# A change to a kernel

A Trainium2 kernel in Tile. Each change is traced through the code before it is run; then its result is given, and at the end why.

## The inputs

From the reference program:

~~~python
D_MODEL = 1024
BATCH = 1
SEQ = 1024
DEPTH = 2
DEC_BATCH = 8
DEC_SEQ = 1
PAST_LEN = 8192
PAGE_SIZE = 128
N_MIXERS = 2
EXPAND = 2
D_INNER = EXPAND * D_MODEL
A_EXPAND_RATIO = 128
A_HEADS = D_MODEL // A_EXPAND_RATIO
A_DK = A_EXPAND_RATIO
A_DV = D_INNER // A_HEADS
A_CHUNK = 64
B_CHUNK = 128
B_GROUPS = 8
B_DG = D_INNER // B_GROUPS
PLE_DIM = 256
N_A = (DEPTH + 1) // 2
N_B = DEPTH // 2
EPS = 1e-6
kernel_name = "hgrn2_chunkmlp_hybrid_step"
_drawn_inputs = setup_inputs
def setup_inputs(seed: int = 0) -> dict:
    key = jax.random.key(seed)
    ks = jax.random.split(key, 24)
    nrm = jax.random.normal
    f32 = jnp.float32
    return {
        "x_prompt": nrm(ks[0], (BATCH, SEQ, D_MODEL), f32),
        "x_sample": nrm(ks[1], (DEC_BATCH, DEC_SEQ, D_MODEL), f32),
        "state_hgrn": nrm(ks[2], (N_A, DEC_BATCH, A_HEADS, A_DK, A_DV), f32),
        "p_prompt": nrm(ks[3], (DEPTH, BATCH, SEQ, PLE_DIM), f32),
        "p_sample": nrm(ks[4], (DEPTH, DEC_BATCH, DEC_SEQ, PLE_DIM), f32),
        "norm_mix": 1.0 + 0.05 * nrm(ks[5], (DEPTH, D_MODEL), f32),
        "w_in_a": nrm(ks[6], (N_A, D_MODEL, 3 * D_INNER), f32) * D_MODEL ** -0.5,
        "lb_logits": nrm(ks[7], (N_A, A_HEADS * A_DK), f32),
        "gnorm_a": 1.0 + 0.05 * nrm(ks[8], (N_A, A_DV), f32),
        "w_out_a": nrm(ks[9], (N_A, D_INNER, D_MODEL), f32) * D_INNER ** -0.5,
        "w_in_b": nrm(ks[10], (N_B, D_MODEL, 3 * D_INNER), f32) * D_MODEL ** -0.5,
        "ln_v_g": 1.0 + 0.05 * nrm(ks[11], (N_B, D_INNER), f32),
        "ln_v_b": 0.02 * nrm(ks[12], (N_B, D_INNER), f32),
        "w_spatial": nrm(ks[13], (N_B, B_GROUPS, B_CHUNK, B_CHUNK), f32) * B_CHUNK ** -0.5,
        "b_spatial": 1.0 + 0.1 * nrm(ks[14], (N_B, B_GROUPS, B_CHUNK), f32),
        "w_out_b": nrm(ks[15], (N_B, D_INNER, D_MODEL), f32) * D_INNER ** -0.5,
        "norm_ple": 1.0 + 0.05 * nrm(ks[16], (DEPTH, D_MODEL), f32),
        "w_ple_gate": nrm(ks[17], (DEPTH, D_MODEL, D_MODEL), f32) * D_MODEL ** -0.5,
        "w_ple_proj": nrm(ks[18], (DEPTH, PLE_DIM, D_MODEL), f32) * PLE_DIM ** -0.5,
        "norm_final": 1.0 + 0.05 * nrm(ks[19], (D_MODEL,), f32),
    }
def setup_inputs(seed=0):
    import zlib
    import numpy as np
    out = dict(_drawn_inputs(seed))
    spreads = {}
    factors = {'ln_v_b': 2.907, 'norm_ple': 5.219}
    for name, (base, spread) in spreads.items():
        noise = np.random.default_rng([zlib.crc32(name.encode()), seed]).standard_normal(out[name].shape)
        drawn = base * np.exp(spread * noise) if base else spread * noise
        out[name] = __import__('jax').numpy.asarray(drawn.astype(out[name].dtype))
    for name, factor in factors.items():
        out[name] = (out[name] * factor).astype(out[name].dtype)
    return out
~~~

## The kernel

This version passes the check below. Parts that the changes do not touch are left out, as marked.

~~~python
from contextlib import ExitStack
import concourse.bass as bass
import concourse.tile as tile
from concourse import mybir
from concourse._compat import with_exitstack
F32 = mybir.dt.float32
F32R = mybir.dt.float32r
I32 = mybir.dt.int32
U8 = mybir.dt.uint8
AF = mybir.ActivationFunctionType
ALU = mybir.AluOpType
PSUM = bass.MemoryType.PSUM
DRAM = bass.MemoryType.DRAM
P = 128
D = 1024
KT = D // P
SEQ = 1024
NS = 8
T = SEQ + NS
DI = 2048
MI = DI // P
NH = 8
DV = 256
PD = 256
EPS = 1e-6
CLAMP = 2.0 ** -26
OFF = (0, 384, 768)
W = (384, 384, 264)
NT = (3, 3, 2)
CH = (0, 1, 2)
class Ticks:
    def __init__(self):
        self.now = 0
        self.procs = []
    def spawn(self, gen, delay=0):
        self.procs.append([self.now + delay, None, gen])
    def tick(self):
        self.now += 1
        for p in list(self.procs):
            self._run(p)
    def _run(self, p):
# ... lines 42 to 54 left out
def trunk_kernel(ctx, tc, xT, st, pT, nrm, wina, lbl, gna, wouta, winb, lng, lnb, lngr, lnbr,
# ... lines 56 to 58 left out
    V, A, G, PE = nc.vector, nc.scalar, nc.gpsimd, nc.tensor
    ctx.enter_context(tc.manual_schedule(engines={mybir.EngineType.PE}))
    tk = Ticks()
    def pool(stack, name, bufs=1, **kw):
        return stack.enter_context(tc.tile_pool(name=name, bufs=bufs, reuse_waits="tile", **kw))
    cp = pool(ctx, "const")
    dram = ctx.enter_context(tc.tile_pool(name="dram", bufs=1, space=DRAM))
    wp = pool(ctx, "wts", 2)
    pp = pool(ctx, "psum", space=PSUM)
    p2 = [None]
    ident = cp.tile([P, P], F32, name="ident")
    ones = cp.tile([P, P], F32, name="ones")
    g32 = cp.tile([P, 5, KT], F32, name="g32")
    oz_h = [dram.tile([P, MI, W[c]], F32, name=f"ozh{c}") for c in CH]
    oz_l = [dram.tile([P, MI, W[c]], F32, name=f"ozl{c}") for c in CH]
    ppd = [[dram.tile([P, T], F32, name=f"ppd{l}_{m}") for m in range(KT)] for l in range(2)]
    order = [("p", 0, 0)]
    for h in range(NH):
        order += [("a", 8 + h), ("a", h), ("a", 16 + 2 * h), ("a", 17 + 2 * h),
                  ("a", 32 + 2 * h), ("a", 33 + 2 * h)]
    order += [("p", 0, 1)]
    order += [("oa", m, f) for m in range(KT) for f in range(2)]
    order += [("g", 0, m) for m in range(KT)]
    order += [("b", MI + m) for m in range(MI)]
    for g in range(8):
        order += [("b", 2 * g), ("b", 2 * g + 1), ("b", 2 * MI + 2 * g), ("b", 2 * MI + 2 * g + 1)]
    order += [("p", 1, 0), ("p", 1, 1)]
    order += [("ob", m, f) for m in range(KT) for f in range(2)]
# ... lines 87 to 89 left out
    def load(n):
# ... lines 91 to 95 left out
        stg = wp.tile([P, 1024], F32, name="wstg")
        hi = wp.tile([P, 1024], F32R, name="whi")
        lo = wp.tile([P, 1024], F32R, name="wlo")
# ... lines 99 to 102 left out
    taken = [0]
    def take(*key):
        n = taken[0]
        assert order[n] == key, (order[n], key)
        load(n)
        load(n + 1)
        taken[0] += 1
        return loaded[n]
    def split(hi, lo, src, eng=V):
        A.copy(hi, src)
        eng.tensor_tensor(lo, src, hi.bitcast(F32), ALU.subtract)
    def mm3(ps, wh, wl, xh, xl, first, last):
        PE.matmul(ps, wh, xh, start=first, stop=False)
        PE.matmul(ps, wh, xl, start=False, stop=False)
        PE.matmul(ps, wl, xh, start=False, stop=last)
    def blk(t, j):
        return t[:, j * P:(j + 1) * P]
    def newton_rsqrt(sp, e, n):
        xh = sp.tile([P, n], F32, name=f"nr_x{n}", bufs=2)
        a = sp.tile([P, n], F32, name=f"nr_a{n}", bufs=2)
        y = sp.tile([P, n], F32, name=f"nr_y{n}", bufs=2)
        V.tensor_scalar(a.bitcast(I32), e.bitcast(I32), 1, None, ALU.logical_shift_right)
        V.tensor_scalar(xh, e, -0.5, None, ALU.mult)
        V.tensor_scalar(y.bitcast(I32), a.bitcast(I32), -1.0, float(0x5F3759DF), ALU.mult, ALU.add)
        for _ in range(3):
            if n == 1:
                V.scalar_tensor_tensor(a, y, xh, y, ALU.mult, ALU.mult)
            else:
                V.tensor_tensor(a, y, y, ALU.mult)
                V.tensor_tensor(a, a, xh, ALU.mult)
            V.scalar_tensor_tensor(y, a, 1.5, y, ALU.add, ALU.mult)
        return y
    def drain(fill=None, per=0):
        while tk.procs:
            for _ in range(per):
                if next(fill, None) is None:
                    fill, per = None, 0
                    break
            tk.tick()
    def accum_sq(sp, ssq, src, first, w, eng=G):
        if first:
            A.activation(ssq, src, AF.Square)
        else:
            sq = sp.tile([P, 384], F32, name="tmp", bufs=4)
            A.activation(sq[:, :w], src, AF.Square)
            eng.tensor_tensor(ssq, ssq, sq[:, :w], ALU.add)
    def norm_sum(sp, ssq, c):
        nt = NT[c]
        cols = nt + (c == 2)
        pss = pp.tile([P, 512], F32, name="pss", tag="po", bufs=1)
        e = sp.tile([P, 3], F32, name="rms_e", bufs=2)
        if c == 2:
            V.memset(e, 1.0)
        for i in range(cols):
            n = min(P, W[c] - i * P)
            PE.matmul(pss[:n, i:i + 1], ssq[:, i * P:i * P + n], ones[:, 0:1], start=True, stop=True)
        V.tensor_scalar(e[:, :nt], pss[:, :nt], D * EPS, None, ALU.add)
        if c == 2:
            V.tensor_scalar(e[:NS, 2:3], pss[:NS, 2:3], D * EPS, None, ALU.add)
        y = newton_rsqrt(sp, e, 3)
        dg = sp.tile([P, 384], F32, name="diag", bufs=1)
        for i in range(cols):
            n = min(P, W[c] - i * P)
            V.tensor_scalar(dg[:n, i * P:i * P + n], ident[:n, :n], y[:n, i:i + 1], None, ALU.mult)
        return dg
    def norm_bc(dg, c):
        pbc = p2[0].tile([P, 512], F32, name="pbc", tag="p2", bufs=2)
        for i in range(NT[c] + (c == 2)):
            n = min(P, W[c] - i * P)
            PE.matmul(pbc[:, i * P:i * P + n], ones[:n, :], dg[:n, i * P:i * P + n], start=True, stop=True)
        return pbc
    def norm_proc(sp, ssq, src, gi, hh, hl, c, d=(2, 2)):
        yield d[0]
        dg = norm_sum(sp, ssq, c)
        yield d[1]
        pbc = norm_bc(dg, c)
        w = W[c]
        for j in range(KT):
            t = sp.tile([P, 384], F32, name="tmp", bufs=4)
            V.scalar_tensor_tensor(t[:, :w], src(j), g32[:, gi, j:j + 1], pbc[:, :w], ALU.mult, ALU.mult)
            split(hh[:, j, :], hl[:, j, :], t[:, :w], V if j % 2 else G)
    def proj(wt, xh, xl, c):
        wh, wl = wt
        ps = pp.tile([P, 512], F32, name="ps_proj", tag="mm", bufs=3)
        for k in range(KT):
            mm3(ps[:, :W[c]], blk(wh, k), blk(wl, k), xh[:, k, :], xl[:, k, :], k == 0, k == KT - 1)
            if k == 3:
                tk.tick()
        return ps
    def load_p(ap, l):
        ph, pl = [], []
        for c in CH:
            stg = ap.tile([P, 2, 384], F32, name="pstg", bufs=2)
            nc.sync.dma_start(stg[:, :, :W[c]], pT[l][:, :, OFF[c]:OFF[c] + W[c]])
            a = ap.tile([P, 2, W[c]], F32R, name=f"ph{c}")
            b = ap.tile([P, 2, W[c]], F32R, name=f"pl{c}")
            split(a, b, stg[:, :, :W[c]])
            ph.append(a)
            pl.append(b)
        return ph, pl
    def pple(l, tp, ph, pl, half, stg):
        wh, wl = take("p", l, half)
        for c in CH:
            for mm in range(4):
                ps = pp.tile([P, 512], F32, name="ps_pple", tag="mm", bufs=3)
                for k in range(2):
                    b = 2 * mm + k
                    mm3(ps[:, :W[c]], blk(wh, b), blk(wl, b), ph[c][:, k, :], pl[c][:, k, :], k == 0, k == 1)
                t = tp.tile([P, 384], F32, name="pple_t", tag=stg[0], bufs=stg[1])
                A.copy(t[:, :W[c]], ps[:, :W[c]])
                nc.sync.dma_start(ppd[l][4 * half + mm][:, OFF[c]:OFF[c] + W[c]], t[:, :W[c]])
                yield 1
    def load_zt(zt, c, hf):
        G.dma_start(zt[c, hf][0], oz_h[c][:, 8 * hf:8 * hf + 8, :].bitcast(F32R))
        G.dma_start(zt[c, hf][1], oz_l[c][:, 8 * hf:8 * hf + 8, :].bitcast(F32R))
    def new_zt():
        return {(0, 0): (hh[0], hl[0]), (0, 1): (hh[1], hl[1]), (2, 0): (hh[2], hl[2])}
    def p_in_act(wp_, l):
        fh = hh[2].rearrange("p k t -> p (k t)")[:, :2 * T].rearrange("p (k t) -> p k t", k=2)
        fl = hl[2].rearrange("p k t -> p (k t)")[:, :2 * T].rearrange("p (k t) -> p k t", k=2)
        for c in CH:
            o = slice(OFF[c], OFF[c] + W[c])
            for k in range(2):
                stg = wp_.tile([P, 384], F32, name="sg", bufs=2)
                nc.sync.dma_start(stg[:, :W[c]], pT[l][:, k, o])
                split(fh[:, k, o], fl[:, k, o], stg[:, :W[c]])
        return ([fh[:, :, OFF[c]:OFF[c] + W[c]] for c in CH], [fl[:, :, OFF[c]:OFF[c] + W[c]] for c in CH])
    ap = pool(ctx, "act")
    def new_act():
        return ([ap.tile([P, KT, W[c]], F32R, name=f"bh{c}") for c in CH],
                [ap.tile([P, KT, W[c]], F32R, name=f"bl{c}") for c in CH])
    sA = ExitStack()
    hh, hl = new_act()
    s0 = ExitStack()
    sp = pool(s0, "n0")
    p2[0] = pool(s0, "p2a", space=PSUM)
    xs = [sp.tile([P, KT, W[c]], F32, name=f"xs{c}") for c in CH]
    def load_x(c):
        for j in range(0, KT, 2):
            nc.sync.dma_start(xs[c][:, j:j + 2, :], xT[:, j:j + 2, OFF[c]:OFF[c] + W[c]])
    load_x(0)
    nc.sync.dma_start(ones, cst[1])
    nc.sync.dma_start(ident, cst[0])
    nc.sync.dma_start(g32, nrm)
    load(0)
    ph, pl = load_p(sp, 0)
    load_x(1)
    load(1)
    load_x(2)
    V.tensor_scalar(g32, g32, 32.0, None, ALU.mult)
    fill = pple(0, sp, ph, pl, 0, ("pple_t", 2))
    def first_norm(c):
        ssq = sp.tile([P, W[c]], F32, name=f"ssq0{c}")
        for j in range(KT):
            accum_sq(sp, ssq, xs[c][:, j, :], j == 0, W[c], V if j % 3 else G)
        yield from norm_proc(sp, ssq, lambda j: xs[c][:, j, :], 0, hh[c], hl[c], c, (6, 4))
    for c in CH:
        tk.spawn(first_norm(c), 8 * c)
    for _ in fill:
        tk.tick()
    drain()
    s0.close()
    wa = pool(sA, "workA")
    pa = pool(sA, "psA", space=PSUM)
    mask = wa.tile([P, 2, 384], U8, name="mask")
    for i in range(2):
        mf = wa.tile([P, 384], F32, name="sg", bufs=2)
        nc.sync.dma_start(mf, msk[:, i, :])
        V.tensor_copy(mask[:, i, :], mf)
    gn16 = wa.tile([P, 2], F32, name="gn16")
    nc.sync.dma_start(gn16, gna)
    V.tensor_scalar(gn16, gn16, 16.0, None, ALU.mult)
    lb = wa.tile([P, 4, NH], F32, name="lb")
    nc.sync.dma_start(lb[:, 0, :], lbl)
    V.tensor_tensor(lb[:, 1, :], lb[:, 0, :], lb[:, 0, :], ALU.subtract)
    A.activation(lb[:, 1, :], lb[:, 1, :], AF.Exp)
    V.reciprocal(lb[:, 2, :], lb[:, 1, :])
    V.tensor_tensor(lb[:, 1, :], lb[:, 1, :], lb[:, 2, :], ALU.mult)
    V.tensor_tensor(lb[:, 2, :], lb[:, 1, :], lb[:, 1, :], ALU.subtract)
    V.tensor_scalar(lb[:, 3, :], lb[:, 2, :], -1.0, 1.0, ALU.mult, ALU.add)
    pC = pa.tile([P, 384], F32, name="pC")
    V.memset(pC, 0.0)
    Am = [wa.tile([P, 384], F32, name=f"Am{i}") for i in range(2)]
    for a in Am:
        G.memset(a, 0.0)
    qm = wa.tile([P, NS, 32], F32, name="qm")
    G.memset(qm, 0.0)
    def head_proj(h, r):
        r.update(f=[], k=[], q=[], vh=[], vl=[], zs=[], S={}, dec={}, oz={})
        wf, wq = take("a", 8 + h), None
        def fk(c):
            w = W[c]
            ps = proj(wf, hh[c], hl[c], c)
            f = wa.tile([P, 384], F32, name="f", bufs=3)
            k = wa.tile([P, 384], F32, name="k", bufs=3)
            A.activation(f[:, :w], ps[:, :w], AF.Sigmoid)
            A.activation(k[:, :w], ps[:, :w], AF.Sigmoid, scale=-1.0)
            A.activation(f[:, :w], f[:, :w], AF.Identity, scale=lb[:, 3, h:h + 1], bias=lb[:, 2, h:h + 1])
            A.activation(k[:, :w], k[:, :w], AF.Copy, scale=lb[:, 3, h:h + 1])
            r["f"].append(f)
            r["k"].append(k)
            tk.tick()
        def qq(c):
            w = W[c]
            ps = proj(wq, hh[c], hl[c], c)
            sg = wa.tile([P, 384], F32, name="sg", bufs=2)
            q = wa.tile([P, 384], F32, name="q", bufs=3)
            A.activation(sg[:, :w], ps[:, :w], AF.Sigmoid)
            V.tensor_tensor(q[:, :w], ps[:, :w], sg[:, :w], ALU.mult)
            r["q"].append(q)
            tk.spawn(decay(h, r, c), DEC[c])
            tk.tick()
        if h == 0:
            wq = take("a", h)
            for c in CH:
                fk(c)
                qq(c)
        else:
            for c in CH:
                fk(c)
            wq = take("a", h)
            for c in CH:
                qq(c)
        for c in CH:
            r["vh"].append(wa.tile([P, NT[c], DV], F32R, name=f"vh{c}"))
            r["vl"].append(wa.tile([P, NT[c], DV], F32R, name=f"vl{c}"))
        r["vs"] = wa.tile([NS, DV], F32, name="vs", bufs=1)
        tk.spawn(sample(h, r), 1)
        tk.spawn(recur(h, r), 1)
        for m in range(2):
            wt = take("a", 16 + 2 * h + m)
            for c in CH:
                w = W[c]
                ps = proj(wt, hh[c], hl[c], c)
                vf = wa.tile([P, 384], F32, name="vf", bufs=2)
                A.copy(vf[:, :w], ps[:, :w])
                tk.spawn(v_token_major(h, r, m, c, vf), 2)
                tk.tick()
        for c in CH:
            r["zs"].append(wa.tile([P, 2, W[c]], F32, name=f"zs{c}"))
        def zz(wt, m, c):
            w = W[c]
            ps = proj(wt, hh[c], hl[c], c)
            sg = wa.tile([P, 384], F32, name="sg", bufs=2)
            A.activation(sg[:, :w], ps[:, :w], AF.Sigmoid)
            V.scalar_tensor_tensor(r["zs"][c][:, m, :], ps[:, :w], gn16[:, m:m + 1], sg[:, :w],
                                   ALU.mult, ALU.mult)
            tk.tick()
            if m == 1:
                r[f"z{c}"] = True
        wz = take("a", 32 + 2 * h)
        if h < NH - 1:
            for c in CH:
                zz(wz, 0, c)
            wz = take("a", 33 + 2 * h)
            for c in CH:
                zz(wz, 1, c)
        else:
            wz1 = take("a", 33 + 2 * h)
            zt.update(new_zt())
            for c in (2, 0, 1):
                zz(wz, 0, c)
                zz(wz1, 1, c)
                if c == 2:
                    r["p"] = p_in_act(wa, 0)
                elif c == 0:
                    load_zt(zt, 0, 0)
            r["done"] = True
    def v_token_major(h, r, m, c, vf):
        pt = pp.tile([P, 3, P], F32, name="pt_v", tag="pt", bufs=1)
        for i in range(NT[c]):
            PE.transpose(pt[:, i, :], vf[:, i * P:(i + 1) * P], ident)
        if c == 2:
            PE.transpose(pt[:NS, 2, :], vf[:, 256:264], ident)
            V.tensor_copy(r["vs"][:, m * P:(m + 1) * P], pt[:NS, 2, :])
        split(r["vh"][c][:, :, m * P:(m + 1) * P], r["vl"][c][:, :, m * P:(m + 1) * P], pt[:, :NT[c], :])
        if m:
            r[f"v{c}"] = True
        return
        yield
    DEC = (3, 7, 11)
    def decay(h, r, c):
# ... lines 385 to 387 left out
        E = wa.tile([P, 384], F32, name="E", bufs=1)
        R = wa.tile([P, 384], F32, name="R", bufs=1)
        X = wa.tile([P, 384], F32, name="X", bufs=1)
        Y = wa.tile([P, 384], F32, name="Y", bufs=1)
# ... lines 392 to 407 left out
        p0 = pp.tile([P, 384], F32, name="p0", tag="pA", bufs=1)
# ... lines 409 to 413 left out
        for lv in (1, 2, 4, 8, 16, 32, 64):
# ... lines 415 to 417 left out
            if lv == 8:
                yield 1
                p8 = pp.tile([P, 384], F32, name="p8", tag="pA", bufs=1)
# ... lines 421 to 437 left out
            tn = wa.tile([P, n], F32, name=f"t{2 * lv}", bufs=2 if lv < 64 else 4)
            V.tensor_tensor(tn, t2[:, :, 0], t2[:, :, 1], ALU.mult)
            tcur = tn[:, :]
        asum = wa.tile([P, 384], F32, name="asum", bufs=1)
        V.tensor_tensor(asum[:, :w], am[:, :w], pC[:, :w], ALU.add)
        ah = wa.tile([P, 384], F32R, name="ah", bufs=2)
        al = wa.tile([P, 384], F32R, name="al", bufs=2)
        split(ah[:, :w], al[:, :w], asum[:, :w])
        qh = wa.tile([P, 384], F32R, name="qh", bufs=2)
        ql_ = wa.tile([P, 384], F32R, name="ql", bufs=2)
        split(qh[:, :w], ql_[:, :w], q[:, :w], G)
        yield 2
        pt = pp.tile([P, 3, P], F32, name="pt_k", tag="pt", bufs=1)
        for i in range(NT[c]):
            PE.transpose(pt[:, i, :], blk(k, i), ident)
        kh = wa.tile([P, 384], F32R, name="kh", bufs=2)
        kl_ = wa.tile([P, 384], F32R, name="kl", bufs=2)
        ptf = pt.rearrange("p a b -> p (a b)")
        split(kh[:, :w], kl_[:, :w], ptf[:, :w])
        yield 2
        r["dec"][c] = (ah, al, qh, ql_, kh, kl_, tcur)
    def out_sum(po, ss):
        on = wa.tile([P, DV], F32, name="on", bufs=6)
        A.copy(on, po)
        junk = wa.tile([P, DV], F32, name="junk", bufs=1)
        A.activation(junk, po, AF.Square, accum_out=ss)
        return on
    def out_scale(ss, n):
        e = wa.tile([P, n], F32, name=f"ss_e{n}", bufs=2)
        V.tensor_scalar(e, ss, DV * EPS, None, ALU.add)
        return newton_rsqrt(wa, e, n)
    def out_transpose(on, y):
        A.activation(on, on, AF.Copy, scale=y)
        pt = pp.tile([P, 2, P], F32, name="pt_o", tag="pt", bufs=1)
        for m in range(2):
            PE.transpose(pt[:, m, :], on[:, m * P:(m + 1) * P], ident)
        return pt
    def recur(h, r):
        S = Sh = Sl = None
        for c in CH:
            yield lambda: c in r["dec"] and r.get(f"v{c}")
            ah, al, qh, ql, kh, kl, t128 = r["dec"][c]
            ss = wa.tile([P, 3], F32, name="ss", bufs=2)
            ons = []
            for i in range(NT[c]):
                n = OFF[c] // P + i
                vh, vl = r["vh"][c][:, i, :], r["vl"][c][:, i, :]
                pd = pa.tile([P, DV], F32, name="pd", bufs=1)
                po = pp.tile([P, DV], F32, name="po", tag="po", bufs=1)
# ... lines 487 to 490 left out
                Sn = wa.tile([P, DV], F32, name="S", bufs=2)
# ... lines 492 to 495 left out
                S = Sn
                if n < 7:
                    Sh = wa.tile([P, DV], F32R, name="Sh", bufs=2)
                    Sl = wa.tile([P, DV], F32R, name="Sl", bufs=2)
                    split(Sh, Sl, S)
                else:
                    nc.sync.dma_start(so_p[h], S)
                ons.append(out_sum(po, ss[:, i:i + 1]))
                yield 2
            tk.spawn(finish(h, r, c, ss, ons), 1)
    def finish(h, r, c, ss, ons):
        n = NT[c]
        y = out_scale(ss[:, :n], n)
        yield 1
        yield lambda: r.get(f"z{c}")
        oz = r["oz"][c] = wa.tile([P, 2, 384], F32, name="oz", bufs=2)
        for i in range(n):
            pt = out_transpose(ons[i], y[:, i:i + 1])
            V.tensor_tensor(oz[:, :, i * P:(i + 1) * P], pt, r["zs"][c][:, :, i * P:(i + 1) * P], ALU.mult)
            yield 1
        if c < 2:
            if h == NH - 1:
                yield lambda: r.get("done")
            spill(h, r, c)
            if h == NH - 1 and c == 0:
                load_zt(zt, 0, 1)
    def spill(h, r, c):
        w = W[c]
        ozh = wa.tile([P, 2, 384], F32R, name="ozh", bufs=1)
        ozl = wa.tile([P, 2, 384], F32R, name="ozl", bufs=1)
        split(ozh[:, :, :w], ozl[:, :, :w], r["oz"][c][:, :, :w], G)
        nc.sync.dma_start(oz_h[c][:, 2 * h:2 * h + 2, :], ozh[:, :, :w].bitcast(F32))
        nc.sync.dma_start(oz_l[c][:, 2 * h:2 * h + 2, :], ozl[:, :, :w].bitcast(F32))
    def sample(h, r):
        q, f, k = r["q"][2], r["f"][2], r["k"][2]
        qs = wa.tile([P, 3, NS], F32, name="qs", bufs=1)
        G.tensor_copy(qs[:, 0, :], f[:, 256:264])
        G.tensor_copy(qs[:, 1, :], k[:, 256:264])
        qmv = qm.rearrange("p (c two) x -> p c (two x)", two=2)
        G.tensor_copy(qmv[:, :, 0:34:33], q[:, 256:264].rearrange("p (c two) -> p c two", two=2))
        Ss = []
        for j in range(2):
            S0 = wa.tile([P, 4, DV], F32, name="S0", bufs=2)
            nc.sync.dma_start(S0, st[h].rearrange("p (c two) v -> p two c v", two=2)[:, j])
            Ss.append(S0)
        yield lambda: r.get("v2")
        vd = dram.tile([NS, DV], F32, name=f"vd{h}")
        nc.sync.dma_start(vd, r["vs"])
        for j in range(2):
            S0 = Ss[j]
            vb = wa.tile([P, 4, DV], F32, name="vb", bufs=1)
            nc.sync.dma_start(vb, vd.rearrange("(c two) v -> two c v", two=2)[j].partition_broadcast(P))
            for c in range(4):
                b = 2 * c + j
                A.activation(S0[:, c, :], S0[:, c, :], AF.Copy, scale=qs[:, 0, b:b + 1])
                V.scalar_tensor_tensor(S0[:, c, :], vb[:, c, :], qs[:, 1, b:b + 1], S0[:, c, :],
                                       ALU.mult, ALU.add)
            nc.sync.dma_start(so_s[h].rearrange("p (c two) v -> p two c v", two=2)[:, j], S0)
        yield 10
        pos = pp.tile([P, DV], F32, name="pos", tag="po", bufs=1)
        for j in range(2):
            for c in range(4):
                PE.matmul(pos[32 * c:32 * c + 32, :], qm[:, 2 * c + j, :], Ss[j][:, c, :],
                          start=j == 0, stop=j == 1)
        ss = wa.tile([P, 1], F32, name="ss1", bufs=1)
        on = out_sum(pos, ss)
        yield 1
        y = out_scale(ss, 1)
        yield 2
        yield lambda: r.get("z2") and 2 in r["oz"]
        pt = out_transpose(on, y)
        oz = r["oz"][2]
        pv = pt.rearrange("p m (c x) -> p m c x", x=32)[:, :, :, 0:2]
        for m in range(2):
            V.tensor_tensor(oz[:, m, 256:264].rearrange("p (c x) -> p c x", x=2), pv[:, m],
                            r["zs"][2][:, m, 256:264].rearrange("p (c x) -> p c x", x=2), ALU.mult)
        yield 5
        spill(h, r, 2)
    zt = {}
    for h in range(NH):
        r = {}
        head_proj(h, r)
    ph, pl = r["p"]
    fill = pple(0, wa, ph, pl, 1, ("vf", 2))
    drain(fill, 2)
    for _ in fill:
        pass
    sA.close()
    hp = pool(ctx, "h", side="right")
    hr = [[hp.tile([P, W[c]], F32, name=f"h{c}_{m}") for m in range(KT)] for c in CH]
    sp = pool(ctx, "small", side="right")
    p2[0] = pool(ctx, "p2b", space=PSUM)
    def new_ssq():
        return [sp.tile([P, W[c]], F32, name=f"ssq{c}", bufs=1) for c in CH]
    def out_phase(key, zt, ssq, first, done):
        with ExitStack() as s:
            zp = pool(s, "oz")
            def load_h(m):
                if first and m < KT:
                    for c in CH:
                        nc.sync.dma_start(hr[c][m], xT[:, m, OFF[c]:OFF[c] + W[c]])
            load_h(0)
            load_h(1)
            for c, hf in ((1, 0), (1, 1), (2, 1)):
                zt[c, hf] = (zp.tile([P, 8, W[c]], F32R, name=f"zh{c}{hf}"),
                             zp.tile([P, 8, W[c]], F32R, name=f"zl{c}{hf}"))
            for c, hf in ((1, 0), (1, 1), (2, 0), (2, 1)):
                load_zt(zt, c, hf)
            for m in range(KT):
                wts = [take(key, m, hf) for hf in range(2)]
                load_h(m + 2)
                for c in CH:
                    ps = pp.tile([P, 512], F32, name="ps_o", tag="mm", bufs=3)
                    for hf in range(2):
                        zh, zl = zt[c, hf]
                        for k in range(8):
                            mm3(ps[:, :W[c]], blk(wts[hf][0], k), blk(wts[hf][1], k), zh[:, k, :], zl[:, k, :],
                                hf == 0 and k == 0, hf == 1 and k == 7)
                            if k % 4 == 3:
                                tk.tick()
                    V.tensor_tensor(hr[c][m], hr[c][m], ps[:, :W[c]], ALU.add)
                    accum_sq(sp, ssq[c], hr[c][m], m == 0, W[c])
                    if m == KT - 1:
                        done(c)
    def ple(l, ep, hh, hl, ssq, done):
        def group(m, c, wg, pj):
            w = W[c]
            pg = proj(wg, hh[c], hl[c], c)
            gt = sp.tile([P, 384], F32, name="tmp", bufs=4)
            A.activation(gt[:, :w], pg[:, :w], AF.Sigmoid)
            V.tensor_tensor(gt[:, :w], gt[:, :w], pj[:, OFF[c]:OFF[c] + w], ALU.mult)
            V.tensor_tensor(hr[c][m], hr[c][m], gt[:, :w], ALU.add)
            accum_sq(sp, ssq[c], hr[c][m], m == 0, w)
            tk.tick()
        def start(m):
            pj = ep.tile([P, T], F32, name="pj", bufs=2)
            nc.sync.dma_start(pj, ppd[l][m])
            return take("g", l, m), pj
        def pair(m):
            a, b = start(m), start(m + 1)
            for c in CH:
                group(m, c, *a)
                group(m + 1, c, *b)
                if m == KT - 2:
                    done(c)
# ... lines 641 to 645 left out
        pair(KT - 2)
    def norm_spawn(c, ssq, gi, act):
        tk.spawn(norm_proc(sp, ssq[c], lambda j: hr[c][j], gi, act[0][c], act[1][c], c))
    ssq = new_ssq()
# ... lines 650 to 657 left out
    hh, hl = hn
    wb = pool(sB, "workB")
    vraw = [dram.tile([P, 8, DV], F32, name=f"vraw{g}") for g in range(8)]
    lg = wb.tile([P, 2, MI], F32, name="lg")
    nc.sync.dma_start(lg[:, 0, :], lng)
    nc.sync.dma_start(lg[:, 1, :], lnb)
    wst = wb.tile([P, 8, P], F32, name="wst")
    nc.sync.dma_start(wst, wsp)
    G.affine_select(wst, wst, [[0, 8], [1, P]], ALU.is_ge, 0.0, base=0, channel_multiplier=-1)
    bspb = wb.tile([P, 8, P], F32, name="bspb")
    nc.sync.dma_start(bspb, bsp.partition_broadcast(P))
    w0 = wb.tile([P, 8, 1], F32, name="w0")
    nc.sync.dma_start(w0, wsp[0, :, 0:1].partition_broadcast(P))
    rw = wb.tile([P, 8, P], F32, name="rw")
    def row_sums():
        for g in range(8):
            pr = pp.tile([P, 512], F32, name="pr", tag="po", bufs=1)
            PE.matmul(pr[:, :P], ones, wst[:, g, :], start=True, stop=True)
            V.tensor_copy(rw[:, g, :], pr[:, :P])
            yield 3
    tk.spawn(row_sums(), 20)
    stats = wb.tile([P, 8, MI, 6], F32, name="stats")
    gvs = wb.tile([P, MI, NS], F32, name="gvs")
    def vgroup(wt, m, c):
        w = W[c]
        ps = proj(wt, hh[c], hl[c], c)
        gv = wb.tile([P, 384], F32, name="gv", bufs=3)
        A.activation(gv[:, :w], ps[:, :w], AF.Gelu_apprx_tanh)
        if c == 2:
            G.tensor_copy(gvs[:, m, :], gv[:, 256:264])
        tk.spawn(vstore(m, c, gv), 2)
        tk.tick()
    def vstore(m, c, gv):
        pt = pp.tile([P, 3, P], F32, name="pt_g", tag="pt", bufs=1)
        for i in range(NT[c]):
            PE.transpose(pt[:, i, :], gv[:, i * P:(i + 1) * P], ident)
        gt = wb.tile([P, 3, P], F32, name="gtok", bufs=2)
        A.copy(gt[:, :NT[c], :], pt[:, :NT[c], :])
        n0 = OFF[c] // P
        for i in range(NT[c]):
            V.bn_stats(stats[:, n0 + i, m, :], gt[:, i, :])
        nc.sync.dma_start(vraw[m // 2][:, n0:n0 + NT[c], (m % 2) * P:(m % 2 + 1) * P], gt[:, :NT[c], :])
        return
        yield
# ... lines 702 to 706 left out
        wt = take("b", MI + m)
        for c in CH:
            vgroup(wt, m, c)
    mv = wb.tile([P, 8, 2], F32, name="mv")
    ss_ = wb.tile([P, MI, NS], F32, name="ss_")
    ln = {}
    def layer_norm():
        for n in range(8):
            V.bn_aggr(mv[:, n, :], stats[:, n].rearrange("p m s -> p (m s)"))
        ve = wb.tile([P, 8], F32, name="ve")
        V.tensor_scalar(ve, mv[:, :, 1], EPS, None, ALU.add)
        ln["rstd"] = newton_rsqrt(wb, ve, 8)
        sv = wb.tile([P, MI, NS], F32, name="sv")
        sx = wb.tile([P, MI, NS], F32, name="sx")
        s1 = wb.tile([P, NS], F32, name="s1")
        se = wb.tile([P, 8], F32, name="se")
        def reduce(src):
            V.tensor_reduce(s1, src.rearrange("p m b -> p b m"), mybir.AxisListType.X, ALU.add)
        def total():
            pr = pp.tile([P, 512], F32, name="pr", tag="po", bufs=1)
            PE.matmul(pr[:, :NS], ones, s1, start=True, stop=True)
            return pr
# ... lines 729 to 738 left out
        sr_e = wb.tile([P, 8], F32, name="sr_e")
        V.tensor_scalar(sr_e, pr[:, :NS], 1.0 / DI, EPS, ALU.mult, ALU.add)
        srs = newton_rsqrt(wb, sr_e, 8)
        bc = lambda col: col.rearrange("p (m o) -> p m o", o=1).broadcast_to([P, MI, NS])
        V.tensor_tensor(sx, sx, srs.rearrange("p (o b) -> p o b", o=1).broadcast_to([P, MI, NS]), ALU.mult)
        V.tensor_tensor(sx, sx, bc(lg[:, 0, :]), ALU.mult)
        V.tensor_tensor(sv, sx, bc(lg[:, 1, :]), ALU.add)
        nc.sync.dma_start(cv_s, sv)
        for g in range(8):
            V.tensor_scalar(ss_[:, 2 * g:2 * g + 2, :], sv[:, 2 * g:2 * g + 2, :], w0[:, g, 0:1],
                            bspb[:, g, 0:1], ALU.mult, ALU.add)
    tk.spawn(layer_norm(), 4)
    def spatial(g, mm, c, vn, u, wt, bt):
        m = 2 * g + mm
        w, nt, n0 = W[c], NT[c], OFF[c] // P
        pss = p2[0].tile([P, 3, P], F32, name="psp", tag="p2", bufs=2)
        for i in range(nt):
            PE.matmul(pss[:, i, :], vn[:, n0 + i, mm * P:(mm + 1) * P], wst[:, g, :], start=True, stop=True)
        s = wb.tile([P, 384], F32, name="s", bufs=2)
        V.scalar_tensor_tensor(s[:, :nt * P].rearrange("p (n t) -> p n t", t=P), pss[:, :nt, :],
                               lg[:, 0, m:m + 1],
                               bt.rearrange("p (o t) -> p o t", o=1).broadcast_to([P, nt, P]),
# ... lines 761 to 763 left out
        G.tensor_tensor(s[:, :w], s[:, :w], u[:, :w], ALU.mult)
        ps = proj(wt, hh[c], hl[c], c)
        sg = wb.tile([P, 384], F32, name="sg", bufs=2)
        A.activation(sg[:, :w], ps[:, :w], AF.Sigmoid)
        V.tensor_tensor(sg[:, :w], sg[:, :w], ps[:, :w], ALU.mult)
        V.tensor_tensor(s[:, :w], s[:, :w], sg[:, :w], ALU.mult)
        yh = wb.tile([P, 384], F32R, name="yh", bufs=2)
        yl = wb.tile([P, 384], F32R, name="yl", bufs=2)
        split(yh[:, :w], yl[:, :w], s[:, :w])
        nc.sync.dma_start(oz_h[c][:, m, :], yh[:, :w].bitcast(F32))
        nc.sync.dma_start(oz_l[c][:, m, :], yl[:, :w].bitcast(F32))
        tk.tick()
    for g in range(8):
        us = [[None] * 3, [None] * 3]
        for mm in range(2):
            wt = take("b", 2 * g + mm)
            for c in CH:
                ps = proj(wt, hh[c], hl[c], c)
                u = wb.tile([P, 384], F32, name="u", bufs=6)
                A.activation(u[:, :W[c]], ps[:, :W[c]], AF.Gelu_apprx_tanh)
                us[mm][c] = u
                tk.tick()
        vn = wb.tile([P, 8, DV], F32, name="vn", bufs=2)
        nc.sync.dma_start(vn, vraw[g])
        for n in range(8):
            V.tensor_scalar(vn[:, n, :], vn[:, n, :], mv[:, n, 0:1], ln["rstd"][:, n:n + 1], ALU.subtract, ALU.mult)
        gb = wb.tile([P, 2, DV], F32, name="gb", bufs=2)
        nc.sync.dma_start(gb[:, 0, :], lngr[g].partition_broadcast(P))
        nc.sync.dma_start(gb[:, 1, :], lnbr[g].partition_broadcast(P))
        cv = wb.tile([P, DV], F32, name="cv", bufs=2)
# ... lines 794 to 796 left out
        def bias(mm):
            bt = wb.tile([P, P], F32, name="bt", bufs=2)
            V.scalar_tensor_tensor(bt, rw[:, g, :], lg[:, 1, 2 * g + mm:2 * g + mm + 1], bspb[:, g, :],
                                   ALU.mult, ALU.add)
            return take("b", 2 * MI + 2 * g + mm), bt
        if g < 7:
            for mm in range(2):
                wz = bias(mm)
                for c in CH:
                    spatial(g, mm, c, vn, us[mm][c], *wz)
        else:
            wz = bias(0), bias(1)
            zt = new_zt()
            for c in (2, 0, 1):
                for mm in range(2):
                    spatial(g, mm, c, vn, us[mm][c], *wz[mm])
                if c == 2:
                    ph, pl = p_in_act(wb, 1)
                elif c == 0:
                    load_zt(zt, 0, 0)
            load_zt(zt, 0, 1)
    for half in range(2):
        for _ in pple(1, wb, ph, pl, half, ("gv", 3)):
            tk.tick()
    sB.close()
    ssq3 = new_ssq()
    act3 = new_act()
    out_phase("ob", zt, ssq3, False, lambda c: norm_spawn(c, ssq3, 3, act3))
    with ExitStack() as sE:
        ep = pool(sE, "end")
        ssq4 = new_ssq()
        def final(c):
            yield 1
            dg = norm_sum(sp, ssq4[c], c)
            yield 2
            pbc = norm_bc(dg, c)
            for j in range(KT):
                t = ep.tile([P, 384], F32, name="yt", bufs=4)
                V.scalar_tensor_tensor(t[:, :W[c]], hr[c][j], g32[:, 4, j:j + 1], pbc[:, :W[c]],
                                       ALU.mult, ALU.mult)
                nc.sync.dma_start(yT[:, j, OFF[c]:OFF[c] + W[c]], t[:, :W[c]])
        ple(1, ep, act3[0], act3[1], ssq4, lambda c: tk.spawn(final(c)))
        drain()
def kernel(**inputs):
    import numpy as np
# ... lines 842 to 847 left out
    def fm(a):
        return cc(a.T.reshape(a.shape[1] // P, P, a.shape[0]).transpose(1, 0, 2))
    def vec(a):
        return cc(a.reshape(-1, P).T)
    def wtiles(w):
        K, M = w.shape
        return cc(w.reshape(K // P, P, M // P, P).transpose(2, 1, 0, 3).reshape(M // P, P, K))
    x = np.concatenate([i["x_prompt"].reshape(SEQ, D), i["x_sample"].reshape(NS, D)])
    pt = [fm(np.concatenate([i["p_prompt"][l].reshape(SEQ, PD), i["p_sample"][l].reshape(NS, PD)]))
          for l in range(2)]
# ... lines 858 to 861 left out
    msk = np.stack([np.tile(m0, (1, 3)), np.tile(m1, (1, 3))], axis=1).astype(np.float32)
    def wo(w):
        t = wtiles(w)
        return cc(t.reshape(KT, P, 2, 1024).transpose(0, 2, 1, 3))
    def wpj(w):
        t = wtiles(w)
        return cc(t.reshape(2, 4, P, 2 * P).transpose(0, 2, 1, 3).reshape(2, P, 1024))
# ... lines 869 to 875 left out
        gna=vec(i["gnorm_a"][0]),
# ... lines 877 to 888 left out
        msk=cc(msk),
# ... lines 890 to 894 left out
    for n, a in arrays.items():
        feed["in_" + n] = a
        args.append(nc.dram_tensor("in_" + n, a.shape, _mybir.dt.from_np(a.dtype), kind="ExternalInput").ap())
    for n, s in outs.items():
        args.append(nc.dram_tensor("out_" + n, s, _mybir.dt.float32, kind="ExternalOutput").ap())
# ... lines 900 to 910 left out
~~~

## The check

Each version is built for the chip and then run in the instruction-level simulator with its race detector on. The run must end, and the outputs must be finite and agree with the reference within bounds. A version can fail by a data race, a semaphore race, a deadlock, NaN or inf, wrong values, a read of memory that it has not written, or a refusal by the build. The simulator fills memory that was never written with NaN and refuses most reads of bytes that still belong to an earlier tile. Tile gives a tile its slot at its first write; tiles of one tag take their slots in the order in which the code first writes them, while other ready work may be reordered; a deadlock over slots is found when the kernel is built.

## Change 1, to the kernel above

~~~diff
--- before.py
+++ after.py
@@ -24,6 +24,8 @@
 PD = 256
 EPS = 1e-6
 CLAMP = 2.0 ** -26
+PRI = 400
+FILL0 = 8
 OFF = (0, 384, 768)
 W = (384, 384, 264)
 NT = (3, 3, 2)
@@ -69,8 +71,7 @@
     ident = cp.tile([P, P], F32, name="ident")
     ones = cp.tile([P, P], F32, name="ones")
     g32 = cp.tile([P, 5, KT], F32, name="g32")
-    oz_h = [dram.tile([P, MI, W[c]], F32, name=f"ozh{c}") for c in CH]
-    oz_l = [dram.tile([P, MI, W[c]], F32, name=f"ozl{c}") for c in CH]
+    ozd = [dram.tile([P, MI, W[c]], F32, name=f"ozd{c}") for c in CH]
     ppd = [[dram.tile([P, T], F32, name=f"ppd{l}_{m}") for m in range(KT)] for l in range(2)]
     order = [("p", 0, 0)]
     for h in range(NH):
@@ -173,7 +174,8 @@
         return pbc
     def norm_proc(sp, ssq, src, gi, hh, hl, c, d=(2, 2)):
         yield d[0]
-        dg = norm_sum(sp, ssq, c)
+        with tc.high_priority(offset=PRI):
+            dg = norm_sum(sp, ssq, c)
         yield d[1]
         pbc = norm_bc(dg, c)
         w = W[c]
@@ -212,9 +214,12 @@
                 A.copy(t[:, :W[c]], ps[:, :W[c]])
                 nc.sync.dma_start(ppd[l][4 * half + mm][:, OFF[c]:OFF[c] + W[c]], t[:, :W[c]])
                 yield 1
-    def load_zt(zt, c, hf):
-        G.dma_start(zt[c, hf][0], oz_h[c][:, 8 * hf:8 * hf + 8, :].bitcast(F32R))
-        G.dma_start(zt[c, hf][1], oz_l[c][:, 8 * hf:8 * hf + 8, :].bitcast(F32R))
+    def load_zt(tp, zt, c, hf):
+        zh, zl = zt[c, hf]
+        for k in range(0, 8, 2):
+            stg = tp.tile([P, 2, 384], F32, name="zstg", bufs=2)
+            nc.sync.dma_start(stg[:, :, :W[c]], ozd[c][:, 8 * hf + k:8 * hf + k + 2, :])
+            split(zh[:, k:k + 2, :], zl[:, k:k + 2, :], stg[:, :, :W[c]])
     def new_zt():
         return {(0, 0): (hh[0], hl[0]), (0, 1): (hh[1], hl[1]), (2, 0): (hh[2], hl[2])}
     def p_in_act(wp_, l):
@@ -233,6 +238,7 @@
                 [ap.tile([P, KT, W[c]], F32R, name=f"bl{c}") for c in CH])
     sA = ExitStack()
     hh, hl = new_act()
+    fq = pool(sA, "fkq")
     s0 = ExitStack()
     sp = pool(s0, "n0")
     p2[0] = pool(s0, "p2a", space=PSUM)
@@ -255,24 +261,8 @@
         ssq = sp.tile([P, W[c]], F32, name=f"ssq0{c}")
         for j in range(KT):
             accum_sq(sp, ssq, xs[c][:, j, :], j == 0, W[c], V if j % 3 else G)
-        yield from norm_proc(sp, ssq, lambda j: xs[c][:, j, :], 0, hh[c], hl[c], c, (6, 4))
-    for c in CH:
-        tk.spawn(first_norm(c), 8 * c)
-    for _ in fill:
-        tk.tick()
-    drain()
-    s0.close()
-    wa = pool(sA, "workA")
-    pa = pool(sA, "psA", space=PSUM)
-    mask = wa.tile([P, 2, 384], U8, name="mask")
-    for i in range(2):
-        mf = wa.tile([P, 384], F32, name="sg", bufs=2)
-        nc.sync.dma_start(mf, msk[:, i, :])
-        V.tensor_copy(mask[:, i, :], mf)
-    gn16 = wa.tile([P, 2], F32, name="gn16")
-    nc.sync.dma_start(gn16, gna)
-    V.tensor_scalar(gn16, gn16, 16.0, None, ALU.mult)
-    lb = wa.tile([P, 4, NH], F32, name="lb")
+        yield from norm_proc(sp, ssq, lambda j: xs[c][:, j, :], 0, hh[c], hl[c], c, (4, 3))
+    lb = fq.tile([P, 4, NH], F32, name="lb")
     nc.sync.dma_start(lb[:, 0, :], lbl)
     V.tensor_tensor(lb[:, 1, :], lb[:, 0, :], lb[:, 0, :], ALU.subtract)
     A.activation(lb[:, 1, :], lb[:, 1, :], AF.Exp)
@@ -280,6 +270,58 @@
     V.tensor_tensor(lb[:, 1, :], lb[:, 1, :], lb[:, 2, :], ALU.mult)
     V.tensor_tensor(lb[:, 2, :], lb[:, 1, :], lb[:, 1, :], ALU.subtract)
     V.tensor_scalar(lb[:, 3, :], lb[:, 2, :], -1.0, 1.0, ALU.mult, ALU.add)
+    def fk(h, r, wt, c):
+        w = W[c]
+        ps = proj(wt, hh[c], hl[c], c)
+        f = fq.tile([P, 384], F32, name="f", bufs=3)
+        k = fq.tile([P, 384], F32, name="k", bufs=3)
+        A.activation(f[:, :w], ps[:, :w], AF.Sigmoid)
+        A.activation(k[:, :w], ps[:, :w], AF.Sigmoid, scale=-1.0)
+        A.activation(f[:, :w], f[:, :w], AF.Identity, scale=lb[:, 3, h:h + 1], bias=lb[:, 2, h:h + 1])
+        A.activation(k[:, :w], k[:, :w], AF.Copy, scale=lb[:, 3, h:h + 1])
+        r["f"].append(f)
+        r["k"].append(k)
+        tk.tick()
+    def qq(h, r, wt, c):
+        w = W[c]
+        ps = proj(wt, hh[c], hl[c], c)
+        sg = fq.tile([P, 384], F32, name="sg", bufs=2)
+        q = fq.tile([P, 384], F32, name="q", bufs=3)
+        A.activation(sg[:, :w], ps[:, :w], AF.Sigmoid)
+        V.tensor_tensor(q[:, :w], ps[:, :w], sg[:, :w], ALU.mult)
+        r["q"].append(q)
+        tk.tick()
+    def new_head():
+        return dict(f=[], k=[], q=[], vh=[], vl=[], zs=[], dec={}, oz={})
+    for c in CH:
+        tk.spawn(first_norm(c), 4 * c)
+    for i, _ in enumerate(fill):
+        tk.tick()
+        if i == FILL0:
+            break
+    r0 = new_head()
+    wf = take("a", 8)
+    fk(0, r0, wf, 0)
+    for _ in fill:
+        tk.tick()
+    fk(0, r0, wf, 1)
+    wq = take("a", 0)
+    qq(0, r0, wq, 0)
+    fk(0, r0, wf, 2)
+    qq(0, r0, wq, 1)
+    qq(0, r0, wq, 2)
+    assert not tk.procs
+    s0.close()
+    wa = pool(sA, "workA")
+    pa = pool(sA, "psA", space=PSUM)
+    mask = wa.tile([P, 2, 384], U8, name="mask")
+    for i in range(2):
+        mf = fq.tile([P, 384], F32, name="sg", bufs=2)
+        nc.sync.dma_start(mf, msk[:, i, :])
+        V.tensor_copy(mask[:, i, :], mf)
+    gn16 = wa.tile([P, 2], F32, name="gn16")
+    nc.sync.dma_start(gn16, gna)
+    V.tensor_scalar(gn16, gn16, 16.0, None, ALU.mult)
     pC = pa.tile([P, 384], F32, name="pC")
     V.memset(pC, 0.0)
     Am = [wa.tile([P, 384], F32, name=f"Am{i}") for i in range(2)]
@@ -288,41 +330,17 @@
     qm = wa.tile([P, NS, 32], F32, name="qm")
     G.memset(qm, 0.0)
     def head_proj(h, r):
-        r.update(f=[], k=[], q=[], vh=[], vl=[], zs=[], S={}, dec={}, oz={})
-        wf, wq = take("a", 8 + h), None
-        def fk(c):
-            w = W[c]
-            ps = proj(wf, hh[c], hl[c], c)
-            f = wa.tile([P, 384], F32, name="f", bufs=3)
-            k = wa.tile([P, 384], F32, name="k", bufs=3)
-            A.activation(f[:, :w], ps[:, :w], AF.Sigmoid)
-            A.activation(k[:, :w], ps[:, :w], AF.Sigmoid, scale=-1.0)
-            A.activation(f[:, :w], f[:, :w], AF.Identity, scale=lb[:, 3, h:h + 1], bias=lb[:, 2, h:h + 1])
-            A.activation(k[:, :w], k[:, :w], AF.Copy, scale=lb[:, 3, h:h + 1])
-            r["f"].append(f)
-            r["k"].append(k)
-            tk.tick()
-        def qq(c):
-            w = W[c]
-            ps = proj(wq, hh[c], hl[c], c)
-            sg = wa.tile([P, 384], F32, name="sg", bufs=2)
-            q = wa.tile([P, 384], F32, name="q", bufs=3)
-            A.activation(sg[:, :w], ps[:, :w], AF.Sigmoid)
-            V.tensor_tensor(q[:, :w], ps[:, :w], sg[:, :w], ALU.mult)
-            r["q"].append(q)
-            tk.spawn(decay(h, r, c), DEC[c])
-            tk.tick()
-        if h == 0:
-            wq = take("a", h)
+        if h:
+            wt = take("a", 8 + h)
             for c in CH:
-                fk(c)
-                qq(c)
+                fk(h, r, wt, c)
+            wt = take("a", h)
+            for c in CH:
+                qq(h, r, wt, c)
+                tk.spawn(decay(h, r, c), DEC[c])
         else:
             for c in CH:
-                fk(c)
-            wq = take("a", h)
-            for c in CH:
-                qq(c)
+                tk.spawn(decay(h, r, c), 4 * c)
         for c in CH:
             r["vh"].append(wa.tile([P, NT[c], DV], F32R, name=f"vh{c}"))
             r["vl"].append(wa.tile([P, NT[c], DV], F32R, name=f"vl{c}"))
@@ -343,7 +361,7 @@
         def zz(wt, m, c):
             w = W[c]
             ps = proj(wt, hh[c], hl[c], c)
-            sg = wa.tile([P, 384], F32, name="sg", bufs=2)
+            sg = fq.tile([P, 384], F32, name="sg", bufs=2)
             A.activation(sg[:, :w], ps[:, :w], AF.Sigmoid)
             V.scalar_tensor_tensor(r["zs"][c][:, m, :], ps[:, :w], gn16[:, m:m + 1], sg[:, :w],
                                    ALU.mult, ALU.mult)
@@ -364,9 +382,9 @@
                 zz(wz, 0, c)
                 zz(wz1, 1, c)
                 if c == 2:
-                    r["p"] = p_in_act(wa, 0)
+                    r["p"] = p_in_act(fq, 0)
                 elif c == 0:
-                    load_zt(zt, 0, 0)
+                    load_zt(wa, zt, 0, 0)
             r["done"] = True
     def v_token_major(h, r, m, c, vf):
         pt = pp.tile([P, 3, P], F32, name="pt_v", tag="pt", bufs=1)
@@ -466,8 +484,7 @@
         e = wa.tile([P, n], F32, name=f"ss_e{n}", bufs=2)
         V.tensor_scalar(e, ss, DV * EPS, None, ALU.add)
         return newton_rsqrt(wa, e, n)
-    def out_transpose(on, y):
-        A.activation(on, on, AF.Copy, scale=y)
+    def out_transpose(on):
         pt = pp.tile([P, 2, P], F32, name="pt_o", tag="pt", bufs=1)
         for m in range(2):
             PE.transpose(pt[:, m, :], on[:, m * P:(m + 1) * P], ident)
@@ -506,11 +523,13 @@
     def finish(h, r, c, ss, ons):
         n = NT[c]
         y = out_scale(ss[:, :n], n)
-        yield 1
+        for i in range(n):
+            A.activation(ons[i], ons[i], AF.Copy, scale=y[:, i:i + 1])
+        yield 2
         yield lambda: r.get(f"z{c}")
         oz = r["oz"][c] = wa.tile([P, 2, 384], F32, name="oz", bufs=2)
         for i in range(n):
-            pt = out_transpose(ons[i], y[:, i:i + 1])
+            pt = out_transpose(ons[i])
             V.tensor_tensor(oz[:, :, i * P:(i + 1) * P], pt, r["zs"][c][:, :, i * P:(i + 1) * P], ALU.mult)
             yield 1
         if c < 2:
@@ -518,14 +537,10 @@
                 yield lambda: r.get("done")
             spill(h, r, c)
             if h == NH - 1 and c == 0:
-                load_zt(zt, 0, 1)
+                load_zt(wa, zt, 0, 1)
     def spill(h, r, c):
         w = W[c]
-        ozh = wa.tile([P, 2, 384], F32R, name="ozh", bufs=1)
-        ozl = wa.tile([P, 2, 384], F32R, name="ozl", bufs=1)
-        split(ozh[:, :, :w], ozl[:, :, :w], r["oz"][c][:, :, :w], G)
-        nc.sync.dma_start(oz_h[c][:, 2 * h:2 * h + 2, :], ozh[:, :, :w].bitcast(F32))
-        nc.sync.dma_start(oz_l[c][:, 2 * h:2 * h + 2, :], ozl[:, :, :w].bitcast(F32))
+        nc.sync.dma_start(ozd[c][:, 2 * h:2 * h + 2, :], r["oz"][c][:, :, :w])
     def sample(h, r):
         q, f, k = r["q"][2], r["f"][2], r["k"][2]
         qs = wa.tile([P, 3, NS], F32, name="qs", bufs=1)
@@ -561,9 +576,10 @@
         on = out_sum(pos, ss)
         yield 1
         y = out_scale(ss, 1)
+        A.activation(on, on, AF.Copy, scale=y)
         yield 2
         yield lambda: r.get("z2") and 2 in r["oz"]
-        pt = out_transpose(on, y)
+        pt = out_transpose(on)
         oz = r["oz"][2]
         pv = pt.rearrange("p m (c x) -> p m c x", x=32)[:, :, :, 0:2]
         for m in range(2):
@@ -573,7 +589,7 @@
         spill(h, r, 2)
     zt = {}
     for h in range(NH):
-        r = {}
+        r = new_head() if h else r0
         head_proj(h, r)
     ph, pl = r["p"]
     fill = pple(0, wa, ph, pl, 1, ("vf", 2))
@@ -590,6 +606,7 @@
     def out_phase(key, zt, ssq, first, done):
         with ExitStack() as s:
             zp = pool(s, "oz")
+            sz = pool(s, "zstg")
             def load_h(m):
                 if first and m < KT:
                     for c in CH:
@@ -600,7 +617,7 @@
                 zt[c, hf] = (zp.tile([P, 8, W[c]], F32R, name=f"zh{c}{hf}"),
                              zp.tile([P, 8, W[c]], F32R, name=f"zl{c}{hf}"))
             for c, hf in ((1, 0), (1, 1), (2, 0), (2, 1)):
-                load_zt(zt, c, hf)
+                load_zt(sz, zt, c, hf)
             for m in range(KT):
                 wts = [take(key, m, hf) for hf in range(2)]
                 load_h(m + 2)
@@ -754,7 +771,7 @@
         pss = p2[0].tile([P, 3, P], F32, name="psp", tag="p2", bufs=2)
         for i in range(nt):
             PE.matmul(pss[:, i, :], vn[:, n0 + i, mm * P:(mm + 1) * P], wst[:, g, :], start=True, stop=True)
-        s = wb.tile([P, 384], F32, name="s", bufs=2)
+        s = wb.tile([P, 384], F32, name="s", bufs=4)
         V.scalar_tensor_tensor(s[:, :nt * P].rearrange("p (n t) -> p n t", t=P), pss[:, :nt, :],
                                lg[:, 0, m:m + 1],
                                bt.rearrange("p (o t) -> p o t", o=1).broadcast_to([P, nt, P]),
@@ -767,11 +784,7 @@
         A.activation(sg[:, :w], ps[:, :w], AF.Sigmoid)
         V.tensor_tensor(sg[:, :w], sg[:, :w], ps[:, :w], ALU.mult)
         V.tensor_tensor(s[:, :w], s[:, :w], sg[:, :w], ALU.mult)
-        yh = wb.tile([P, 384], F32R, name="yh", bufs=2)
-        yl = wb.tile([P, 384], F32R, name="yl", bufs=2)
-        split(yh[:, :w], yl[:, :w], s[:, :w])
-        nc.sync.dma_start(oz_h[c][:, m, :], yh[:, :w].bitcast(F32))
-        nc.sync.dma_start(oz_l[c][:, m, :], yl[:, :w].bitcast(F32))
+        nc.sync.dma_start(ozd[c][:, m, :], s[:, :w])
         tk.tick()
     for g in range(8):
         us = [[None] * 3, [None] * 3]
@@ -813,8 +826,8 @@
                 if c == 2:
                     ph, pl = p_in_act(wb, 1)
                 elif c == 0:
-                    load_zt(zt, 0, 0)
-            load_zt(zt, 0, 1)
+                    load_zt(wb, zt, 0, 0)
+            load_zt(wb, zt, 0, 1)
     for half in range(2):
         for _ in pple(1, wb, ph, pl, half, ("gv", 3)):
             tk.tick()
@@ -827,7 +840,8 @@
         ssq4 = new_ssq()
         def final(c):
             yield 1
-            dg = norm_sum(sp, ssq4[c], c)
+            with tc.high_priority(offset=PRI):
+                dg = norm_sum(sp, ssq4[c], c)
             yield 2
             pbc = norm_bc(dg, c)
             for j in range(KT):
~~~

### Trace

1. Hunks in order.
 - Constants `PRI`, `FILL0`.
 - `oz_h`/`oz_l` become one fp32 DRAM tile `ozd[c]`.
 - `norm_sum` goes under `tc.high_priority`.
 - `load_zt` stages fp32 in `zstg` (2 slots) and splits on chip.
 - New pool `fq`, holding `lb,f,k,q,sg`.
 - `fk`/`qq` hoisted; head 0's f and q projections run inside the first norm phase.
 - Mask and `gn16` setup come later; head 0 decay delays become `4 * c`.
 - `zz` and `p_in_act` use `fq`.
 - The scaling leaves `out_transpose`; `finish` yields 2.
 - `spill` is one DMA.
 - `out_phase` gains pool `sz`.
 - `s` goes to 4 slots; `yh`/`yl` are removed.
 - The final norm gets priority.

2. Is `hh[c]` written in the code before `fk` reads it? Take a yield as a delay in ticks (`_run` is left out). Spawns are due at 0, 4, 8, with `(4, 3)`. c0: squares at tick 1, sum at 5, split at 8. The fill breaks at i=8, after tick 9, so `fk(0, r0, wf, 0)` finds `hh[0]`. c1: 4, 8, 11. c2: 8, 12, 15. `fk` c0 makes ticks 10 and 11; the three fills left of 12 make 12 to 14. `fk` c1 reads `hh[1]` from tick 11 and makes 15 and 16. `fk` c2 comes after qq's 17 and 18, with `hh[2]` from 15. `assert not tk.procs` holds.

3. Weight order: `("p",0,0)`, `("a",8)`, `("a",0)`, then 16; `take` keeps to `order`. Two slots: `take("a", 8)` issues load(2) while the fill still reads tile 0. Load 2 waits for those matmuls, and the PE reaches them without needing tile 2. `take("a", 0)` issues load(3) into `wf`'s slot; qq c0 uses tile 2, fk c2 uses tile 1, and load 3 is first read in the v phase. No cycle.

4. Pool nesting: `fq` opens on `sA` before `s0` and survives `s0.close()`; `wa` then opens above it. PSUM: `mm` 3, `po` 1, `pt` 1, `pA` 1, plus `p2` 2, is 8; later `pC` and `pd` replace `p2`. `lb` has all its writes before `fk`. The mask's `sg` is now in `fq` and is written by its DMA first.

5. Space.
 - Norm phase: act 66048, weights 24576, const 1184, `fq` about 17024, `n0` about 70700; about 179500 bytes.
 - Work A: `ozh`+`ozl` 6144 go, `zstg` 6144 comes, so no growth.
 - `out_phase`: 66048+24576+1184+66048 (`oz`)+6144+33024 (`h`)+12064 (`small`) = 209088, against about 208 KiB.
 - Work B: base 136896. Printed `wb` tiles: tables and stats 16032; `gv`,`gtok` 7680; small layer-norm tiles 1920; `s` 6144; `sg` 3072; `u` 9216; `vn` 16384; `gb`,`cv`,`bt` 7168; `zstg` 6144; total 73760. Together 210656, about 2,200 bytes below. The Trainium skill's SBUF page gives about 208 KiB as usable. Tiles in left-out lines could narrow this; the printed lines fit.

6. `ozd` values: previously split before the store, now after the load; the same `A.copy` and subtract give the same bits. Shapes: stage `[P,2,W]` into `zh[:, k:k+2, :]`, k = 0, 2, 4, 6. The DMA is fp32 to fp32, so HWDGE on sync needs no cast, consistent with the skill's DMA page. ScalarE copy and VectorE subtract read and write SBUF only.

7. Does `load_zt` read bytes not yet stored? Head 7, c=0, half 0 reads heads 0 to 3, spilled long before. Half 1 follows `spill(h, r, c)` for c=0 in `finish`. Phase B: half 0 needs m 0 to 7, half 1 comes after the loop. The loads overwrite `hh[0]`, `hh[1]`, `hh[2]` after their last `proj` in the code, and tile dependencies order these. The c=2 spill is 5 ticks after `sample`'s write, and `finish` needs one more tick for i=1, so all 264 columns are there.

8. `finish` scales `ons[i]` before `yield 2`; each `on` is scaled once, `sample`'s too. `on` has 6 slots and head 0 makes 9. The seventh comes after on0's transposes, which are after z0 at tick 20. Removing the scale from the transpose shortens `y`'s life and adds no PE wait.

9. Head 0 decays: are delays 0, 4, 8 too early? Count from `head_proj` start. v_token_major runs at 3, 5, 7, 9, 11, 13. `recur` sees v0 at 10 and, if `dec[0]` is there by then, does n=0, 1, 2 at 10, 12, 14. Decay 2 starts at 8; with printed yields 1 and 2 its `pt_k` is at 11+H, H being delays in the left-out part. Its `kh` is the third of 2 slots and needs c0's `kh`, last read by n=2. `pt` has one slot: if `pt_k` comes before a `pt_v` and that before n=2 on the PE, nothing moves. That is so for H of 0 to 2. With H=3, `pt_k` is at 14, the decay runs before `recur` in the same tick and no `pt` user lies between.

10. Calibrating H: the old head 0 started decay 2 at tick 22 with v starting at 12, relative 10. With H=0 its `pt_k` would fall at 25 beside the last `pt_v`, ahead of n=2 at 26, which is the same cycle. Since that version passes, H is at least 1 under this reading. The new start is two ticks earlier, so H of 3 or more clears it.

11. The other side: the decays are now due 4 ticks apart, against 8 before in head 0 and 6 in later heads. `E`, `R`, `X`, `Y` have one slot each, and a later chunk's PE work could precede an earlier chunk's last level. The levels' PE work is left out; a span above about four ticks would cross. The printed lines show one yield inside the levels, which is short enough. Steps 9 and 11 stay open on `decay`'s unseen lines and are not guessed at.

12. `s` with 4 slots: the DMA reads `s` directly, and the slot's reuse waits for that DMA. `p_in_act(fq, 0)` uses two `sg` slots, as `zz` does.

13. Weighing: data flow, values, order of weights and printed space close. The riskiest new read is `fk(0, r0, wf, 0)` on `hh[0]`, closed by `if i == FILL0:` with `(4, 3)`. The main risk is a deadlock over `pt` and `kh` in head 0, set by `tk.spawn(decay(h, r, c), 4 * c)` and yields not shown; next is tight space in work B. A pass is forecast, with deadlock the chief alternative.

Verdict before the run: it passes the check (chance of passing: 62 in 100).

### Result

The version passed the check.

## Why change 1 passed

A near version deadlocked:

~~~text
DeadlockException: Deadlock detected!
Tile whi_411 (needed by I-414, InstTensorCopy from kernel.py::101) is waiting for a slot of tag 'whi' (without tag= or offset=, a tile's tag is its name) of pool 'wts' (bufs=2); all of that tag's slots are held by whi_119, whi_147.
Tile wstg_764 (needed by I-767, InstDMACopy from kernel.py::100) is waiting for a slot of tag 'wstg' (without tag= or offset=, a tile's tag is its name) of pool 'wts' (bufs=2); all of that tag's slots are held by wstg_410, wstg_416.
If the tiles on a line above must be live at the same time, raise bufs= for their tag or give some of them another tag.
  line 914, in kernel: with _tile.TileContext(nc) as tc:
~~~

From that version to this one:

~~~diff
--- before.py
+++ after.py
@@ -301,14 +301,14 @@
             break
     r0 = new_head()
-    wf, wq = take("a", 8), take("a", 0)
-    for c in CH:
-        fk(0, r0, wf, c)
-        qq(0, r0, wq, c)
-        for i, _ in enumerate(fill):
-            tk.tick()
-            if i == 3:
-                break
+    wf = take("a", 8)
+    fk(0, r0, wf, 0)
     for _ in fill:
-        pass
+        tk.tick()
+    fk(0, r0, wf, 1)
+    wq = take("a", 0)
+    qq(0, r0, wq, 0)
+    fk(0, r0, wf, 2)
+    qq(0, r0, wq, 1)
+    qq(0, r0, wq, 2)
     assert not tk.procs
     s0.close()
~~~

The change could most easily have broken at the weight slots: tags `wstg`, `whi` and `wlo` have two each, and head 0 now takes weights while the first `pple` fill is unfinished.

`order` starts ("p",0,0), ("a",8), ("a",0). `take("a", 8)` issues load(2), which needs the slot of the fill's weights. In this version the PE gets `fk(0, r0, wf, 0)`, which needs only load 1, then `for _ in fill: tk.tick()` emits the last fill matmuls. Only afterwards does `qq(0, r0, wq, 0)` read load 2. Load 3 needs `wf`'s slot, freed after fk c2; no matmul before that needs load 3.

The near version ran `qq(0, r0, wq, c)` for c=0 before the remaining fills. The PE is manually scheduled, so qq waited for load 2, load 2 for the fill's slot, and that for matmuls queued behind qq. In the message, `whi_411` waits while `whi_119` and `whi_147` hold both slots: likely load 2 against loads 0 and 1, though no matmul is named. `wstg_764` is likely load 4, stuck behind loads 2 and 3.

The rule comes from the code's PE order plus the message's slot rule. The earlier kernel emptied `fill` before `take("a", 8)`.

On a chip. No chip run of this version is shown, and a pass in the simulator leaves that open.

The trace in hindsight. The forecast was right. Step 3 decided it: "the PE reaches them without needing tile 2" is exactly what the near version lacked. The tick counts of step 2 and the byte totals of step 5 (209088 and 210656) recount correctly. Steps 9 to 11 rested on the left-out lines of `decay`: their H is not known from the printed code, and the trace left them open. The pass settles that the shorter delays `4 * c` cause no deadlock over `pt`, `kh`, `E`, `R`, `X` or `Y` in this build, and that work B fits. The deadlock over `pt` and `kh` that the trace ranked as the main risk does not occur in the passing version.

To carry over. When projections are moved in among unfinished matmuls on a manually ordered PE, check for each matmul that the slot of its weights is freed by matmuls already ahead of it in that order.
